# A change to a kernel

A Trainium2 kernel in Tile. Each change is traced through the code before it is run; then its result is given, and at the end why.

## The reference

~~~python
import jax, jax.numpy as jnp
from jax import lax
import numpy as np
D_MODEL = 1024
BATCH = 1
SEQ = 512
DEPTH = 2
CHUNK = 64
N_MIXERS = 2
HEAD_SIZE = 64
N_HEADS = D_MODEL // HEAD_SIZE
D_FF = 4 * D_MODEL
CONV_WIDTH = 3
D_DECAY_LORA = 64
D_AAA_LORA = 64
D_MV_LORA = 32
D_GATE_LORA = 160
N_CONV_LAYERS = (DEPTH + 1) // 2
N_RWKV_LAYERS = DEPTH // 2
N_VRES = max(N_RWKV_LAYERS - 1, 0)
N_MOD = 6
NORM_EPS = 1e-6
GN_EPS = 64e-5
kernel_name = "hybrid_shortconv_rwkv7_adaln_encoder"
def _rmsnorm(x, g):
    x32 = x.astype(jnp.float32)
    y = x32 * lax.rsqrt(jnp.mean(x32 * x32, axis=-1, keepdims=True) + NORM_EPS)
    return (y * g.astype(jnp.float32)).astype(x.dtype)
def _modulate(h, shift, scale):
    return h * (1 + scale[:, None, :]) + shift[:, None, :]
def _short_conv_mixer(h, w_in, conv_w, w_out):
    bch = h @ w_in
    b_gate, c_gate, hv = jnp.split(bch, 3, axis=-1)
    u = c_gate * hv
    conv = lax.conv_general_dilated(
        u, conv_w[:, None, :], window_strides=(1,),
        padding=[(CONV_WIDTH - 1, 0)],
        dimension_numbers=('NWC', 'WIO', 'NWC'),
        feature_group_count=D_MODEL)
    return (b_gate * conv) @ w_out
def _wkv7_scan(r, w, k, v, a, b):
    bsz, seq = r.shape[0], r.shape[1]
    def to_chunks(t):
        return t.transpose(1, 0, 2, 3).reshape(seq // CHUNK, CHUNK, bsz, N_HEADS, HEAD_SIZE)
    def frame_step(state, inp):
        r_t, w_t, k_t, v_t, a_t, b_t = inp
        sa = jnp.einsum('bhvk,bhk->bhv', state, a_t)
        state = (state * w_t[:, :, None, :]
                 + sa[..., None] * b_t[:, :, None, :]
                 + v_t[..., None] * k_t[:, :, None, :])
        y_t = jnp.einsum('bhvk,bhk->bhv', state, r_t)
        return state, y_t
    def chunk_step(state, inp_chunk):
        return lax.scan(frame_step, state, inp_chunk)
    s0 = jnp.zeros((bsz, N_HEADS, HEAD_SIZE, HEAD_SIZE), jnp.float32)
    inputs = (to_chunks(r), to_chunks(w), to_chunks(k), to_chunks(v), to_chunks(a), to_chunks(b))
    _, y = lax.scan(chunk_step, s0, inputs)
    return y.reshape(seq, bsz, N_HEADS, HEAD_SIZE).transpose(1, 0, 2, 3)
def _rwkv7_mixer(h, v_first, vres, mu, w_rkv, w_o, w0, w1, w2, a0, a1, a2,
                 g1, g2, k_k, k_a, r_k, ln_w, ln_b):
    bsz, seq, d = h.shape
    h_prev = jnp.pad(h, ((0, 0), (1, 0), (0, 0)))[:, :-1]
    xx = h_prev - h
    xr, xw, xk, xv, xa, xg = h[None] + xx[None] * mu[:, None, None, :]
    r, k, v = jnp.einsum('nbsd,nde->nbse', jnp.stack([xr, xk, xv]), w_rkv)
    w = -jax.nn.softplus(-(w0 + jnp.tanh(xw @ w1) @ w2)) - 0.5
    a = jax.nn.sigmoid(a0 + (xa @ a1) @ a2)
    g = jax.nn.sigmoid(xg @ g1) @ g2
    if vres is None:
        v_first = v
    else:
        v0, v1, v2 = vres
        v = v + (v_first - v) * jax.nn.sigmoid(v0 + (xv @ v1) @ v2)
    def heads(t):
        return t.reshape(bsz, seq, N_HEADS, HEAD_SIZE).astype(jnp.float32)
    kk = heads(k * k_k)
    kk = kk / jnp.maximum(jnp.sqrt(jnp.sum(kk * kk, axis=-1, keepdims=True)), 1e-12)
    k = k * (1 + (a - 1) * k_a)
    rh, kh, vh, ah = heads(r), heads(k), heads(v), heads(a)
    decay = jnp.exp(-jnp.exp(heads(w)))
    y = _wkv7_scan(rh, decay, kh, vh, -kk, kk * ah)
    mean = jnp.mean(y, axis=-1, keepdims=True)
    var = jnp.mean(jnp.square(y - mean), axis=-1, keepdims=True)
    y = (y - mean) * lax.rsqrt(var + GN_EPS)
    y = y * ln_w.reshape(N_HEADS, HEAD_SIZE) + ln_b.reshape(N_HEADS, HEAD_SIZE)
    bonus = jnp.sum(rh * kh * r_k, axis=-1, keepdims=True) * vh
    out = ((y + bonus).reshape(bsz, seq, d).astype(h.dtype) * g) @ w_o
    return out, v_first
def setup_inputs(seed: int = 0) -> dict:
    key = jax.random.key(seed)
    ks = iter(jax.random.split(key, 40))
    D = D_MODEL
    nrm = lambda shape, s: jax.random.normal(next(ks), shape, jnp.float32) * s
    uni = lambda shape, lo, hi: jax.random.uniform(next(ks), shape, jnp.float32, lo, hi)
    NC, NR, NV = N_CONV_LAYERS, N_RWKV_LAYERS, N_VRES
    return {
        "x": nrm((BATCH, SEQ, D), 1.0),
        "c": nrm((BATCH, D), 1.0),
        "norm_g": 1.0 + nrm((DEPTH, 2, D), 0.05),
        "final_g": 1.0 + nrm((D,), 0.05),
        "ada_w": nrm((DEPTH, D, N_MOD * D), 0.5 * D ** -0.5),
        "ada_b": nrm((DEPTH, N_MOD * D), 0.02),
        "conv_w_in": nrm((NC, D, 3 * D), D ** -0.5),
        "conv_w": nrm((NC, CONV_WIDTH, D), CONV_WIDTH ** -0.5),
        "conv_w_out": nrm((NC, D, D), D ** -0.5),
        "rw_mu": uni((NR, 6, D), 0.0, 1.0),
        "rw_w_rkv": nrm((NR, 3, D, D), D ** -0.5),
        "rw_w_o": nrm((NR, D, D), D ** -0.5),
        "rw_w0": uni((NR, D), -6.5, -1.5),
        "rw_w1": nrm((NR, D, D_DECAY_LORA), D ** -0.5),
        "rw_w2": nrm((NR, D_DECAY_LORA, D), 0.1 * D_DECAY_LORA ** -0.5),
        "rw_a0": nrm((NR, D), 0.1),
        "rw_a1": nrm((NR, D, D_AAA_LORA), D ** -0.5),
        "rw_a2": nrm((NR, D_AAA_LORA, D), 0.1 * D_AAA_LORA ** -0.5),
        "rw_g1": nrm((NR, D, D_GATE_LORA), D ** -0.5),
        "rw_g2": nrm((NR, D_GATE_LORA, D), D_GATE_LORA ** -0.5),
        "rw_k_k": 0.85 + nrm((NR, D), 0.05),
        "rw_k_a": 1.0 + nrm((NR, D), 0.05),
        "rw_r_k": nrm((NR, N_HEADS, HEAD_SIZE), 0.1),
        "rw_ln_w": 1.0 + nrm((NR, D), 0.05),
        "rw_ln_b": nrm((NR, D), 0.02),
        "rw_v0": 1.0 + nrm((NV, D), 0.1),
        "rw_v1": nrm((NV, D, D_MV_LORA), D ** -0.5),
        "rw_v2": nrm((NV, D_MV_LORA, D), 0.1 * D_MV_LORA ** -0.5),
        "mlp_w1": nrm((DEPTH, D, D_FF), D ** -0.5),
        "mlp_w2": nrm((DEPTH, D_FF, D), D_FF ** -0.5),
    }
def reference(x, c, norm_g, final_g, ada_w, ada_b, conv_w_in, conv_w, conv_w_out,
              rw_mu, rw_w_rkv, rw_w_o, rw_w0, rw_w1, rw_w2, rw_a0, rw_a1, rw_a2,
              rw_g1, rw_g2, rw_k_k, rw_k_a, rw_r_k, rw_ln_w, rw_ln_b,
              rw_v0, rw_v1, rw_v2, mlp_w1, mlp_w2):
    c_act = jax.nn.silu(c)
    v_first = None
    for i in range(DEPTH):
        mod = c_act @ ada_w[i] + ada_b[i]
        sh1, sc1, gt1, sh2, sc2, gt2 = jnp.split(mod, N_MOD, axis=-1)
        h = _modulate(_rmsnorm(x, norm_g[i, 0]), sh1, sc1)
        j = i // N_MIXERS
        if i % N_MIXERS == 0:
            y = _short_conv_mixer(h, conv_w_in[j], conv_w[j], conv_w_out[j])
        else:
            vres = None if v_first is None else (rw_v0[j - 1], rw_v1[j - 1], rw_v2[j - 1])
            y, v_first = _rwkv7_mixer(
                h, v_first, vres, rw_mu[j], rw_w_rkv[j], rw_w_o[j], rw_w0[j], rw_w1[j],
                rw_w2[j], rw_a0[j], rw_a1[j], rw_a2[j], rw_g1[j], rw_g2[j], rw_k_k[j],
                rw_k_a[j], rw_r_k[j], rw_ln_w[j], rw_ln_b[j])
        x = x + gt1[:, None, :] * y
        h = _modulate(_rmsnorm(x, norm_g[i, 1]), sh2, sc2)
        x = x + gt2[:, None, :] * (jnp.square(jax.nn.relu(h @ mlp_w1[i])) @ mlp_w2[i])
    return _rmsnorm(x, final_g)
_drawn_inputs = setup_inputs
def setup_inputs(seed=0):
    import zlib
    import numpy as np
    out = dict(_drawn_inputs(seed))
    spreads = {}
    factors = {'rw_w1': 8.0,
     'rw_w2': 8.0,
     'rw_a0': 8.0,
     'rw_a1': 8.0,
     'rw_a2': 8.0,
     'rw_k_k': 3.521,
     'rw_k_a': 3.091,
     'rw_ln_w': 8.0,
     'rw_ln_b': 29.266}
    for name, (base, spread) in spreads.items():
        noise = np.random.default_rng([zlib.crc32(name.encode()), seed]).standard_normal(out[name].shape)
        drawn = base * np.exp(spread * noise) if base else spread * noise
        out[name] = __import__('jax').numpy.asarray(drawn.astype(out[name].dtype))
    for name, factor in factors.items():
        out[name] = (out[name] * factor).astype(out[name].dtype)
    return out
~~~

## The kernel

This version passes the check below. Parts that the changes do not touch are left out, as marked.

~~~python
import math
from contextlib import ExitStack
import concourse.bass as bass
import concourse.tile as tile
from concourse import mybir
from concourse.masks import make_identity
from concourse._compat import with_exitstack
F32 = mybir.dt.float32
F32R = mybir.dt.float32r
AF = mybir.ActivationFunctionType
ALU = mybir.AluOpType
PSUM = bass.MemoryType.PSUM
DRAM = bass.MemoryType.DRAM
P = 128
D = 1024
T = 512
KB = D // P
NFF = 4
C0 = math.exp(-0.5)
NBIG, NTMP, NRAW, NCV = 36, 8, 2, 3
# ... lines 21 to 26 stand in the diff
    ["ng00", "ng01", "ng10", "ng11", "fg"]
    + [f"ab{l}{v}" for l in range(2) for v in range(6)]
    + ["cw0", "cw1", "cw2"] + [f"mu{i}" for i in range(6)]
    + ["w0", "a0", "kk", "ka", "rk", "lnw", "lnb"])}
NVEC = len(VEC)
@with_exitstack
def trunk(ctx: ExitStack, tc: tile.TileContext, x_in, vec_in, c_in, ada0, ada, cin_a, wmain,
          l1_in, g1_in, l2_in, g2_in, out, stop=None):
    nc = tc.nc
    V, A, G, PE = nc.vector, nc.scalar, nc.gpsimd, nc.tensor
    const = ctx.enter_context(tc.tile_pool(name="const", bufs=1))
    ps = ctx.enter_context(tc.tile_pool(name="ps", bufs=8, space=PSUM))
    dram = ctx.enter_context(tc.tile_pool(name="dram", bufs=1, space=DRAM))
# ... lines 40 to 44 left out
    def bank(shape=(P, T)):
        return ps.tile(list(shape), F32, tag="ps", name=f"ps{uid()}")
    def sm(shape, bufs=2):
        return const.tile(list(shape), F32, tag="s" + "_".join(map(str, shape)), name=f"sm{uid()}", bufs=bufs)
    def big(shape=(P, 2, T), dt=F32R):
        return pool.tile(list(shape), dt, tag="b", name=f"b{uid()}", bufs=NBIG)
    def wtile(shape):
        return pool.tile(list(shape), F32R, tag="w", name=f"w{uid()}", bufs=2 * NCV)
    def tmp(dt=F32):
        return pool.tile([P, T], dt, tag="t", name=f"t{uid()}", bufs=NTMP)
    def pair():
        t = big()
        return t[:, 0], t[:, 1]
    def blocks():
        t = [big(dt=F32) for _ in range(KB // 2)]
        return [t[k // 2][:, k % 2] for k in range(KB)]
    x = blocks()
    vec = const.tile([P, NVEC * KB], F32, name="vec")
    cb = big((P, D), F32)
    junk = big((P, D), F32)
    cr, cs = (big((P, D), F32)[0:1] for _ in range(2))
# ... lines 66 to 69 left out
    def vv(n, k=None):
        o = VEC[n] * KB
        return vec[:, o:o + KB] if k is None else vec[:, o + k:o + k + 1]
    ident = const.tile([P, P], F32, name="ident")
# ... lines 74 to 86 left out
    wst = dict(raw={}, cv={}, nraw=0, ncv=0, pos=0, behind=None)
    NW = wmain.shape[0]
    def split(dst_hi, dst_lo, src, eng=None):
        A.copy(dst_hi, src)
        return (eng or V).tensor_tensor(dst_lo, src, dst_hi.bitcast(F32), op=ALU.subtract)
# ... lines 92 to 102 left out
    def w_conv(upto, spare=False):
        while wst["ncv"] < min(upto, NW):
            i = wst["ncv"]
            w_raw(i + 1)
            hi, lo = ((big if spare else wtile)((P, KB, P)) for _ in range(2))
            wst["last"] = split(hi, lo, wst["raw"].pop(i), G if spare else None)
            wst["cv"][i] = (hi, lo)
            wst["ncv"] += 1
    def w_take(n):
        i = wst["pos"]
        wst["pos"] += n
        w_conv(i + n)
        return [wst["cv"].pop(i + q) for q in range(n)]
    def w_ahead():
        w_conv(wst["pos"] + NCV - 1)
        w_raw(wst["pos"] + NCV - 1 + NRAW - 1)
    FULL = slice(0, T)
    HALVES = [slice(0, T // 2), slice(T // 2, T)]
    def passes(dst, whi, wlo, ahi, alo, start, stop):
        PE.matmul(dst, whi, ahi, start=start, stop=False)
        PE.matmul(dst, whi, alo, start=False, stop=False)
        return PE.matmul(dst, wlo, ahi, start=False, stop=stop)
    def linear(n, acts, norm=None):
        ws = w_take(n)
        pt = [bank() for _ in range(n)]
        for sl in HALVES if norm else (FULL,):
            for k in range(KB):
                if norm and sl.start:
                    norm.block(k, sl)
                hi, lo = acts[k]
                for i in range(n):
                    passes(pt[i][:, sl], ws[i][0][:, k, :], ws[i][1][:, k, :], hi[:, sl], lo[:, sl],
                           k == 0, k == KB - 1)
                if norm and sl.start == 0 and k == KCHAIN:
                    norm.chain(HALVES[1])
        w_ahead()
        return pt
# ... lines 140 to 145 left out
        for _ in range(n):
# ... lines 147 to 168 left out
    def rstd_bcast(acc, sl):
        n = (sl.stop - sl.start) // P
        pt = bank((P, n))
# ... lines 172 to 180 left out
        pb = bank((P, n * P))
        PE.matmul(pb, ones, dg[:, :n, :], start=True, stop=True)
        return pb
    def h_block(k, sl, pb, g, sh, hi, lo=None):
# ... lines 185 to 190 left out
    class Norm:
        def __init__(self, l, s, acc, split_h=True):
            self.l, self.s, self.acc, self.split_h, self.h, self.pb = l, s, acc, split_h, None, {}
        def chain(self, sl):
            l, s = self.l, self.s
            if self.h is None:
                self.g = const.tile([P, KB], F32, name=f"gs{l}{s}")
                V.scalar_tensor_tensor(self.g, mods[l, 3 * s + 1], 1.0, vv(f"ng{l}{s}"), op0=ALU.add, op1=ALU.mult)
                self.h = [pair() for _ in range(KB)] if self.split_h else blocks()
            self.pb[sl.start] = rstd_bcast(self.acc, sl)
# ... lines 201 to 208 left out
    class FinalNorm:
        def __init__(self, acc):
            self.acc = acc
        def chain(self, sl):
            self.pb = rstd_bcast(self.acc, sl)
# ... lines 214 to 238 left out
        pt = [bank() for _ in range(n)]
# ... lines 240 to 274 left out
    def keep_warm(n, after=None):
        for _ in range(n):
# ... lines 277 to 293 left out
    with tc.manual_schedule(engines={mybir.EngineType.PE, mybir.EngineType.DVE, mybir.EngineType.Activation}):
        A.activation(cs, cr, AF.Sigmoid)
        V.tensor_tensor(cs, cr, cs, op=ALU.mult)
# ... lines 297 to 313 left out
        A.activation(sd, pm, AF.Sqrt, scale=1.0 / D, bias=epsn)
        V.reciprocal(sd, sd)
        pb = bank()
# ... lines 317 to 325 left out
        for k in range(KB):
# ... lines 327 to 331 left out
            whi, wlo = w
# ... lines 333 to 347 left out
    for j in range(KB):
        pc, pv, pg = [pts[3 * j + i] if 3 * j + i < NPRE else linear(1, h)[0] for i in range(3)]
# ... lines 350 to 352 left out
        V.tensor_tensor(u, cs, pv, op=ALU.mult)
        t = tmp()
        A.activation(t, u, AF.Identity, scale=vv("cw2", j))
        V.scalar_tensor_tensor(t[:, 1:], u[:, :T - 1], vv("cw1", j), t[:, 1:], op0=ALU.mult, op1=ALU.add)
        V.scalar_tensor_tensor(t[:, 2:], u[:, :T - 2], vv("cw0", j), t[:, 2:], op0=ALU.mult, op1=ALU.add)
        V.tensor_tensor(t, t, pg, op=ALU.mult)
# ... lines 359 to 366 left out
    blk = const.tile([P, P], F32, name="blk")
# ... lines 368 to 375 left out
        G.affine_select(out=mk[:, i], in_=mk[:, i], pattern=[[1, P]], compare_op=op, fill=0.0, base=0,
                        channel_multiplier=-1)
# ... lines 378 to 386 left out
    def mix(n, k, sl, hi=None, lo=None, eng=None, split_now=True, eng_u=None):
        w = sl.stop - sl.start
        o = int(sl.start == 0)
        t = tmp()
        if eng_u is not None:
            eng_u.tensor_scalar(t[:, :w], h[k][:, sl], omu[:, n, k:k + 1], None, op0=ALU.mult)
        else:
            A.activation(t[:, :w], h[k][:, sl], AF.Identity, scale=omu[:, n, k:k + 1])
        def rest():
            V.scalar_tensor_tensor(t[:, o:w], h[k][:, sl.start + o - 1:sl.stop - 1], vv(f"mu{n}", k), t[:, o:w],
                                   op0=ALU.mult, op1=ALU.add)
            if hi is None:
                return t
            split(hi[:, sl], lo[:, sl], t[:, :w], eng)
        return rest() if split_now else rest
    class Mixed(Norm):
# ... lines 403 to 405 left out
        def start(self, k, sl):
            if not self.xk:
                h[:] = self.h
                self.xk.extend(pair() for _ in range(KB))
            super().start(k, sl)
            return mix(2, k, sl, *self.xk[k], eng=G, split_now=False, eng_u=(V, None)[k % 2])
# ... lines 412 to 415 left out
    NCH = T // 64
    xs = dram.tile([P, KB, T], F32, name="xs")
    for k in range(KB):
        nc.sync.dma_start(xs[:, k], x[k])
    def load(*srcs):
        t = big(dt=F32).rearrange("p a b -> p (a b)")
        for r0, src in srcs:
            nc.sync.dma_start(t[r0:r0 + src.shape[0], :src.shape[1]], src)
        return t
    def narrow(src, reps):
        t = big((P, KB, P), F32)
        n = src.shape[1] // KB
# ... lines 428 to 442 stand in the diff
                PE.matmul(kkps[:, b, j, :], sq[:, b * P:(b + 1) * P], blk[:, 0:P:64], start=True, stop=True)
        late.append(norms)
    def flush(n):
# ... lines 446 to 452 stand in the diff
            n, k = steps[mixed_n[0]]
# ... lines 454 to 533 stand in the diff
            PE.matmul(pw, w2h[:, ms], wa, start=True, stop=False)
# ... lines 535 to 568 stand in the diff
            V.tensor_tensor(bt, bt, ei, op=ALU.mult)
            V.scalar_tensor_tensor(bt, al, -1.0, bt, op0=ALU.mult, op1=ALU.mult)
            al3 = al.rearrange("p (c t) -> p c t", t=64)
            V.tensor_tensor(al3[:, :, 1:], al3[:, :, 1:], e3[:, :, :63], op=ALU.mult)
            G.tensor_tensor(m, m, ei, op=ALU.mult)
            V.tensor_tensor(kt, kt, m, op=ALU.mult)
        def chunk_matrix(j):
            al, bt = ar[j][:, 0], kb[j][:, 1]
            pab = bank((P, NCH, 64))
            for c in range(NCH):
                for hh in range(2):
                    hr, cs = slice(64 * hh, 64 * hh + 64), slice(64 * c, 64 * c + 64)
                    PE.matmul(pab[hr, c], bt[hr, cs], al[hr, cs], start=True, stop=True)
# ... lines 582 to 600 stand in the diff
            X = big((P, 32, 32), F32)
            nc.sync.dma_start(X, sc1[:, 32 * q:32 * q + 32, 32 * q:32 * q + 32])
            Xs.append(X)
        s1u = sc1.rearrange("(g u r) s t -> s r g u t", r=2, g=4)
        s2u = sc2.rearrange("q (g u r) s t -> q s r g u t", r=2, g=4)
        for g in range(4):
            for par in range(2):
                o = 64 * par
                G.memset(TT[g][o + 32:o + 64, :, 0:32], 0.0)
                nc.sync.dma_start(TT[g][o:o + 32, :, 32:], s1u[0:32, par, g, :, 32:])
        tms = [tmp() for _ in range(3)]
        def substitute(t, after):
            for eng, q, c0, c1, tm in ((V, 0, 0, 32, tms[0]), (V, 1, 0, 24, tms[1]), (G, 1, 24, 32, tms[2])):
                X, c0 = Xs[q], max(c0, t + 1)
                if c0 < c1:
                    w = c1 - c0
                    tv = tm[:, :t * w].rearrange("p (s c) -> p s c", c=w)
                    m = eng.tensor_tensor(tv, X[:, :t, t:t + 1].broadcast_to([P, t, w]),
                                          X[:, t:t + 1, c0:c1].broadcast_to([P, t, w]), op=ALU.mult)
                    if after is not None and eng is V:
                        behind(m, after)
                    eng.tensor_tensor(X[:, :t, c0:c1], X[:, :t, c0:c1], tv, op=ALU.add)
        def inverted():
            for q in range(2):
                X = Xs[q]
                G.memset(X.rearrange("p s t -> p (s t)")[:, 0:1024:33], 1.0)
# ... lines 627 to 631 left out
        def rows_of(hh, other=False):
            o = 64 * (hh ^ other)
            return slice(o, o + 64)
        cuts = [slice(64 * c, 64 * c + 64) for c in range(NCH)]
        He, Arb, BK, SV, pY = {}, {}, {}, {}, {}
        ob = [None] * KB
        gate = [rm]
        def held(ins):
            behind(ins, gate[0])
        def begin(g):
            for hh in range(2):
                BK[g, hh] = big((P, 2, NCH, 64), F32)
                SV[g, hh] = big((P, 2, NCH, 64), F32)
                held(G.memset(SV[g, hh][rows_of(hh), :, 0], 0.0))
            Arb[g] = big((P, 2, NCH, 64), F32)
            if g:
                even(g)
        def even(g):
# ... lines 650 to 673 stand in the diff
            pw = bank((P, 16, 32))
            for u in range(16):
                for o in (0, 64):
                    PE.matmul(pw[o + 32:o + 64, u], TT[g][o:o + 32, u, 32:], T1[o:o + 32, u], start=True, stop=True)
            W1 = tmp().rearrange("p (u t) -> p u t", t=32)
            for o in (0, 64):
                A.copy(W1[o + 32:o + 64], pw[o + 32:o + 64])
            yield 1.0
            pt = bank((P, 16, 32))
            for u in range(16):
                for o in (0, 64):
                    PE.matmul(pt[o:o + 32, u], W1[o + 32:o + 64, u], TT[g][o + 32:o + 64, u, 32:], start=True, stop=True)
            for o in (0, 64):
                A.copy(TT[g][o:o + 32, :, 32:], pt[o:o + 32])
            yield 1.0
        def turned(j, n, src):
            g, p = j // 2, j % 2
            pt = bank((P, 4, P))
            for b in range(4):
                if n < 2:
                    PE.transpose(out=pt[:, b], in_=src[:, b * P:(b + 1) * P], identity=ident)
                else:
                    PE.matmul(pt[:, b], src[:, b * P:(b + 1) * P], cen, start=True, stop=True)
            st = tmp().rearrange("p (b f) -> p b f", f=P)
            A.copy(st, pt)
            for hh in range(2):
                dst = (BK if n < 2 else SV)[g, hh][rows_of(hh, n > 0), p].rearrange("p (b r) f -> p b r f", r=2)
                for par in range(2):
                    held(nc.sync.dma_start(dst[:, :, par], st[rows_of(par), :, 64 * hh:64 * hh + 64]))
        def rotated(j, n, src):
            g, p = j // 2, j % 2
            st = tmp()
            V.transpose(st, src)
            st = st.rearrange("p (c r f) -> p c r f", r=2, f=32)
            for hh in range(2):
                o = rows_of(hh, n > 0).start
                for r in range(2):
                    for a in range(2):
# ... lines 712 to 727 stand in the diff
                        r = rows_of(hh)
                        PE.matmul(prb[r, c], bt[r, cuts[c]], H[hh][r, 1, cuts[c]], start=True, stop=True)
                    if c % 4 == 3:
                        yield 0.85
                held(V.tensor_tensor(Arb[g][:, p], prb, mask[:, 1].unsqueeze(1).broadcast_to([P, NCH, 64]),
                                     op=ALU.mult))
                for q in range(2):
                    pk = bank((P, 4, 2, 64))
                    for c in range(4):
                        for hh in range(2):
                            r = rows_of(hh)
                            cs = cuts[4 * q + c]
                            PE.matmul(pk[rows_of(hh, True), c], kt[r, cs], H[hh][r, :, cs], start=True, stop=True)
                        if c % 2:
                            yield 0.67
                    for hh in range(2):
                        o = rows_of(hh, True)
                        dst = H[hh][o].rearrange("p n (c t) -> p n c t", t=64)[:, :, 4 * q:4 * q + 4]
                        V.tensor_tensor(dst, pk[o].rearrange("p c n t -> p n c t"),
                                        mask[o].unsqueeze(2).broadcast_to([64, 2, 4, 64]), op=ALU.mult)
                kbv = kb[j].rearrange("p n (c t) -> p n c t", t=64)
                (V if g else G).tensor_tensor(kbv, kbv, eend[g][:, p].unsqueeze(1).unsqueeze(3).broadcast_to([P, 2, NCH, 64]),
                                op=ALU.mult)
            for p in range(2):
                j = 2 * g + p
# ... lines 753 to 764 stand in the diff
            if c == 0:
                for p in range(2):
                    pY[js[p]] = bank()
            pt = bank((P, 4, 2, 64))
            for p in range(2):
                for hh in range(2):
                    PE.matmul(pt[rows_of(hh), 0, p], H(p, hh)[:, 0, cuts[c]], SV[g, hh][:, p, c], start=True, stop=True)
            W = pool.tile([P, 2, 64], F32, tag="wc", name=f"wc{uid()}", bufs=2)
            wc = V.tensor_copy(W, pt[:, 0])
            if c == 0:
                gate[0] = wc
            UV = pool.tile([P, 2, 2, 64], F32, tag="uv", name=f"uv{uid()}", bufs=3)
            for hh in range(2):
                o = rows_of(hh, True)
                behind(A.copy(UV[o, hh], SV[g, hh][o, :, c]), wc)
                if 0 < c < NCH - 1:
                    r = rows_of(hh)
                    G.tensor_tensor(SV[g, hh][r, :, c + 1], SV[g, hh][r, :, c],
                                    eend[g][r, :, c:c + 1].broadcast_to([64, 2, 64]), op=ALU.mult)
# ... lines 784 to 786 left out
            for p in range(2):
                for hh in range(2):
                    r = rows_of(hh)
                    PE.matmul(pt[r, 1, p], TT[g][r, 8 * p + c], W[r, p], start=True, stop=True)
            V.tensor_copy(UV[0:64, 0], pt[0:64, 1])
            A.copy(UV[64:, 1], pt[64:, 1])
            fill(budget[1])
            if c < NCH - 1:
                for p in range(2):
                    for hh in range(2):
                        PE.matmul(pt[rows_of(hh), 2, p], BK[g, hh][:, p, c], UV[:, hh, p], start=True, stop=True)
# ... lines 798 to 809 left out
        def post(g):
# ... lines 811 to 818 left out
            for p in range(2):
                for b in range(4):
                    PE.matmul(pv[:, b, p], sqs[p][:, b * P:(b + 1) * P], blk[:, 0:P:64], start=True, stop=True)
            sd = const.tile([P, 4, 2, 2], F32, name=f"sd{g}")
            A.activation(sd, pv, AF.Sqrt, bias=epsg)
            V.reciprocal(sd, sd)
            for p in range(2):
                A.copy(sqs[p].rearrange("p (b h m) -> p b h m", b=4, h=2),
                       sd[:, :, p].unsqueeze(3).broadcast_to([P, 4, 2, 64]))
            yield 2.0
            yield 1.5
            for p in range(2):
                j = 2 * g + p
                pb = bank()
                for b in range(4):
                    PE.transpose(out=pb[:, b * P:(b + 1) * P], in_=sqs[p][:, b * P:(b + 1) * P], identity=ident)
                yw = sqs[p]
                A.activation(yw, pY[j], AF.Identity, scale=vv("lnw", j))
                V.tensor_tensor(yw, yw, pb, op=ALU.mult)
                V.scalar_tensor_tensor(yw, yw, vv("lnb", j), vt[j], op0=ALU.add, op1=ALU.add)
                V.tensor_tensor(yw, yw, gts[p], op=ALU.mult)
                ob[j] = pair()
                split(*ob[j], yw)
                yield 0.6
        def o_part(g, nxt=None):
            ws = w_take(2)
            gt = mods[1, 2]
            def mm(pt, m, sl):
                for i in range(2):
                    hi, lo = ob[2 * g + i]
                    passes(pt[:, sl], ws[i][0][:, m], ws[i][1][:, m], hi[:, sl], lo[:, sl], i == 0, i == 1)
            fin = nxt is not None
            for m in range(KB - NLAST * fin):
                pt = bank()
                mm(pt, m, FULL)
                residual(pt, m, FULL, gt)
                if fin:
                    add_sq(nxt.acc, m, FULL)
                yield 1.3
            if fin:
                last_tiles(lambda pt, i, sl: mm(pt, KB - NLAST + i, sl), gt, nxt)
            else:
                w_conv(wst["pos"] + 2)
# ... lines 862 to 867 stand in the diff
                left[0] += budget
                while left[0] > 0:
                    c = next(gn, None)
                    if c is None:
                        return
                    left[0] -= c
# ... lines 874 to 902 stand in the diff
            fill(1e9)
        filler([post(NG - 1), o_part(NG - 2)])(1e9)
    n11 = Norm(1, 1, new_acc())
    filler([o_part(NG - 1, n11)])(1e9)
    if stop == "rwkv":
        return dump()
    fin = mlp(1, n11, lambda acc: FinalNorm(acc))
    fin.chain(HALVES[1])
# ... lines 911 to 915 left out
def _layout(inp):
# ... lines 917 to 919 left out
    d["x"] = f("x")[0].T.reshape(KB, P, T).transpose(1, 0, 2).reshape(P, KB * T)
    d["c"] = f("c")
    vs = {"ng00": f("norm_g")[0, 0], "ng01": f("norm_g")[0, 1], "ng10": f("norm_g")[1, 0],
          "ng11": f("norm_g")[1, 1], "fg": f("final_g"),
          "w0": f("rw_w0")[0], "a0": f("rw_a0")[0], "kk": f("rw_k_k")[0], "ka": f("rw_k_a")[0],
          "rk": f("rw_r_k")[0].reshape(-1), "lnw": f("rw_ln_w")[0], "lnb": f("rw_ln_b")[0]}
    for l in range(2):
        for v in range(6):
            vs[f"ab{l}{v}"] = f("ada_b")[l, v * D:(v + 1) * D]
# ... lines 929 to 932 left out
    d["vec"] = np.concatenate([vs[n].reshape(KB, P).T for n in VEC], axis=1)
    aw = f("ada_w").transpose(0, 2, 1).reshape(2, 6, KB, P, D)
    d["ada0"] = aw[0, 0:2].transpose(1, 0, 2, 3)
    d["ada"] = np.concatenate([aw[0, 2:].reshape(4 * KB, P, D), aw[1].reshape(6 * KB, P, D)])
    def cols(w):
        m = w.shape[1] // P
        return w.reshape(KB, P, m, P).transpose(2, 1, 0, 3).reshape(m, P, KB * P)
    ci = cols(f("conv_w_in")[0])
# ... lines 941 to 943 left out
    tiles = order[NPRE:]
    tiles += list(cols(f("conv_w_out")[0]))
    def mlp(l):
        up = cols(f("mlp_w1")[l])
        r = []
        for q in range(NFF):
            r += list(up[q * KB:(q + 1) * KB])
            r += list(cols(f("mlp_w2")[l, q * D:(q + 1) * D]))
# ... lines 952 to 958 stand in the diff
    d["l1"] = np.concatenate([f(n)[0].reshape(KB, P, 64).transpose(1, 0, 2).reshape(P, KB * 64) for n in ("rw_w1", "rw_a1")], 1)
    g1v = f("rw_g1")[0].reshape(KB, P, 160).transpose(1, 0, 2)
    d["g1"] = np.concatenate([g1v[:, :, :P].reshape(P, KB * P), g1v[:, :, P:].reshape(P, KB * 32)], 1)
    d["l2"] = np.concatenate([f("rw_w2")[0], f("rw_a2")[0]], 0)
    d["g2"] = f("rw_g2")[0]
    return {k: np.ascontiguousarray(d[k]) for k in _INS}
def kernel(**inputs):
    import numpy as _np
    import concourse.bacc as _bacc
    from concourse.bass_utils import run_bass_kernel_spmd as _run
    nc = _bacc.Bacc("TRN2", target_bir_lowering=False, num_devices=1)
    arrays, args = {}, []
    for n, a in _layout(inputs).items():
        arrays[f"in_{n}"] = a
        args.append(nc.dram_tensor(f"in_{n}", a.shape, mybir.dt.from_np(a.dtype), kind="ExternalInput").ap())
    args.append(nc.dram_tensor("out_0", (P, KB * T), F32, kind="ExternalOutput").ap())
# ... lines 975 to 978 left out
    return _np.ascontiguousarray(o.reshape(P, KB, T).transpose(2, 1, 0).reshape(1, T, D))
~~~

## The check

Each version is built for the chip and then run in the instruction-level simulator with its race detector on. The run must end, and the outputs must be finite and agree with the reference within bounds. A version can fail by a data race, a semaphore race, a deadlock, NaN or inf, wrong values, a read of memory that it has not written, or a refusal by the build. The simulator fills memory that was never written with NaN and refuses most reads of bytes that still belong to an earlier tile. Tile gives a tile its slot at its first write; tiles of one tag take their slots in the order in which the code first writes them, while other ready work may be reordered; a deadlock over slots is found when the kernel is built.

## Change 1, to the kernel above

~~~diff
--- before.py
+++ after.py
@@ -21,6 +21,7 @@
 NPRE, NLAST, NFIRST, KCHAIN = 7, 3, 3, 2
 NAHEAD, JINV, NWARM = 3, 1, 3
 MANUAL = {mybir.EngineType.PE}
+NKEY, RORDER = 5, (4, 5, 6, 7, 0, 1, 2, 3)
 NORM_EPS = 1e-6
 GN_EPS = 64e-5
 VEC = {n: i for i, n in enumerate(
@@ -428,15 +429,17 @@
         for r in range(reps):
             nc.sync.dma_start(t[:, :, r * n:(r + 1) * n], src.rearrange("p (k m) -> p k m", m=n))
         return t
-    kb = []
+    kb, ar = {}, {}
     kkps = bank((P, 4, KB, 2))
-    last = [None]
-    late = []
+    rn = const.tile([P, 4, KB, 2], F32, name="rn")
+    late, nkey = [], [0]
     def key(pt):
-        j = len(kb)
-        kb.append(big(dt=F32))
+        j = nkey[0]
+        nkey[0] += 1
+        if j not in kb:
+            kb[j] = big(dt=F32)
         A.copy(kb[j][:, 0], pt)
-        sq = kb[j][:, 1]
+        sq = ar[j][:, 0] if j in ar else kb[j][:, 1]
         A.activation(sq, pt, AF.Square, scale=vv("kk", j))
         def norms():
             for b in range(4):
@@ -446,7 +449,13 @@
         while late and n:
             late.pop(0)()
             n -= 1
-    steps = [(n, k) for n in (5, 1, 4) for k in range(KB)]
+    def inv_norms(j0, j1):
+        flush(KB)
+        r = rn[:, :, j0:j1]
+        A.activation(r, kkps[:, :, j0:j1], AF.Sqrt)
+        V.tensor_scalar(r, r, 1e-12, None, op0=ALU.max)
+        V.reciprocal(r, r)
+    steps = [(n, k) for n in (1, 4, 5) for k in range(KB)]
     mixed, mixed_n = {}, [0]
     def mix_ahead(upto):
         while mixed_n[0] < min(upto, len(steps)):
@@ -454,80 +463,47 @@
             mixed[n, k] = mix(n, k, FULL)
             mixed_n[0] += 1
     def lora_step(n, k, outs):
-        mix_ahead(steps.index((n, k)) + 1 + NAHEAD)
+        i = steps.index((n, k))
+        mix_ahead(min(i + 1 + NAHEAD, KB * (i // KB + 1 + (n == 1))))
         t = mixed.pop((n, k))
         for pt, w in outs:
             PE.matmul(pt, w[:, k], t, start=k == 0, stop=k == KB - 1)
     def key_tile():
-        mix_ahead(mixed_n[0] + 1)
         key(linear(1, n10.xk)[0])
-    wl = {5: [narrow(g1_in[:, :D], 1), narrow(g1_in[:, D:], 4)],
-          1: [narrow(l1_in[:, :KB * 64], 2)], 4: [narrow(l1_in[:, KB * 64:], 2)]}
+    wl = {1: [narrow(l1_in[:, :KB * 64], 2)], 4: [narrow(l1_in[:, KB * 64:], 2)]}
     pts = linear(NFIRST, n10.xk, n10)
-    g2r, g3r = load((0, g2_in[0:P])), load(*((32 * r, g2_in[P:160]) for r in range(3)))
     w2r, a2r = (load((0, l2_in[64 * i:64 * i + 64]), (64, l2_in[64 * i:64 * i + 64])) for i in range(2))
     mix_ahead(NAHEAD)
     for pt in pts:
         key(pt)
     gs = dram.tile([P, KB, T], F32, name="gs")
+    sp = dram.tile([KB // 2, 2, P, 2 * T], F32, name="sp")
     with tc.manual_schedule(engines=MANUAL):
-        outs = [(bank(), w) for w in wl[5]]
-        for k in range(KB):
-            if k % 4 == 0:
-                key_tile()
-            lora_step(5, k, outs)
-        (pga, _), (pgb, _) = outs
-        gahl, gb3 = pair(), tmp(F32R)
-        gt_ = tmp()
-        A.activation(gt_, pga, AF.Sigmoid)
-        split(*gahl, gt_)
-        gt_ = tmp()
-        A.activation(gt_[0:96], pgb[0:96], AF.Sigmoid)
-        A.copy(gb3[0:96], gt_[0:96])
-        V.tensor_tensor(gb3[32:64], gt_[32:64], gb3[32:64].bitcast(F32), op=ALU.subtract)
-        g2h, g2l, g3 = big((P, D)), big((P, D)), big((P, D))
-        split(g2h, g2l, g2r)
-        A.copy(g3[0:96], g3r[0:96])
-        V.tensor_tensor(g3[64:96], g3r[64:96], g3[64:96].bitcast(F32), op=ALU.subtract)
         w2h, a2h, l2l = big((P, D)), big((P, D)), big((P, D))
         A.copy(w2h, w2r)
         A.copy(a2h, a2r)
         V.tensor_tensor(l2l[0:64], w2r[0:64], w2h[0:64].bitcast(F32), op=ALU.subtract)
         V.tensor_tensor(l2l[64:], a2r[64:], a2h[64:].bitcast(F32), op=ALU.subtract)
-        lora, xr = {}, []
+        lora = {}
+        wahl = big()
+        wa, aa = wahl[:, 0], wahl[:, 1]
         for n in (1, 4):
             lora[n] = bank()
             for k in range(KB):
-                if (n, k) in ((1, 0), (1, 4), (4, 0)):
+                lora_step(n, k, [(lora[n], wl[n][0])])
+                if k % 2:
+                    flush(1)
+                if k == 3 and nkey[0] < NKEY:
                     key_tile()
-                lora_step(n, k, [(lora[n], wl[n][0])])
-                if n == 4:
-                    flush(1)
-                if n == 4:
-                    xr.append(pair())
-                    mix(0, k, FULL, *xr[k])
-        flush(KB)
-        rn = const.tile([P, 4, KB, 2], F32, name="rn")
-        A.activation(rn, kkps, AF.Sqrt)
-        V.tensor_scalar(rn, rn, 1e-12, None, op0=ALU.max)
-        V.reciprocal(rn, rn)
-        wahl = big()
-        wa, aa = wahl[:, 0], wahl[:, 1]
-        wt = tmp()
-        A.activation(wt, lora[1], AF.Tanh)
-        A.copy(wa, wt)
-        V.tensor_tensor(wa[64:], wt[64:], wa[64:].bitcast(F32), op=ALU.subtract)
+            if n == 1:
+                wt = tmp()
+                A.activation(wt, lora[1], AF.Tanh)
+                A.copy(wa, wt)
+                V.tensor_tensor(wa[64:], wt[64:], wa[64:].bitcast(F32), op=ALU.subtract)
         A.copy(aa, lora[4])
         V.tensor_tensor(aa[0:64], lora[4][0:64], aa[0:64].bitcast(F32), op=ALU.subtract)
-        for j in range(KB):
-            ms = slice(j * P, (j + 1) * P)
-            pg = bank()
-            passes(pg, g2h[:, ms], g2l[:, ms], *gahl, True, False)
-            PE.matmul(pg, g3[0:96, ms], gb3[0:96], start=False, stop=True)
-            gt_ = tmp()
-            V.tensor_copy(gt_, pg)
-            nc.sync.dma_start(gs[:, j], gt_)
-        ar = []
+        flush(KB)
+        wl[5] = [narrow(g1_in[:, :D], 1), narrow(g1_in[:, D:], 4)]
         for j in range(KB):
             ms = slice(j * P, (j + 1) * P)
             pw, pa = bank(), bank()
@@ -535,34 +511,37 @@
             PE.matmul(pw, l2l[0:64, ms], wa[0:64], start=False, stop=True)
             PE.matmul(pa, a2h[:, ms], aa, start=True, stop=False)
             PE.matmul(pa, l2l[64:, ms], aa[64:], start=False, stop=True)
-            ar.append(big(dt=F32))
+            ar[j] = big(dt=F32)
+            if j not in kb:
+                kb[j] = big(dt=F32)
             A.activation(ar[j][:, 1], pw, AF.Sigmoid, bias=vv("w0", j))
             sg = A.activation(kb[j][:, 1], pa, AF.Sigmoid, bias=vv("a0", j))
-            if j == KB // 2 - 1:
-                pr = linear(1, xr)[0]
+            if j == 3:
+                key_tile()
+        inv_norms(0, NKEY)
         eend = [const.tile([P, 2, NCH], F32, name=f"eend{g}") for g in range(KB // 2)]
         sc1 = dram.tile([P, 64, 64], F32, name="sc1")
         sc2 = dram.tile([2, P, 32, 32], F32, name="sc2")
-        xv = [pair() for _ in range(KB)]
-        rbs = []
+        rbs = {}
         def repeat_norms(j):
-            if j < KB:
-                rbs.append(tmp())
-                A.copy(rbs[-1].rearrange("p (b h m) -> p b h m", b=4, h=2),
-                       rn[:, :, j, :].unsqueeze(3).broadcast_to([P, 4, 2, 64]))
-        def scaled(j):
+            rbs[j] = tmp()
+            A.copy(rbs[j].rearrange("p (b h m) -> p b h m", b=4, h=2),
+                   rn[:, :, j, :].unsqueeze(3).broadcast_to([P, 4, 2, 64]))
+        def scaled(j, ahead=True):
             al, e, kt, bt = ar[j][:, 0], ar[j][:, 1], kb[j][:, 0], kb[j][:, 1]
+            if j not in rbs:
+                repeat_norms(j)
             V.tensor_tensor_scan(e, cmask, e, 0.0, op0=ALU.mult, op1=ALU.add)
             ei = tmp()
             behind(A.activation(ei, e, AF.Exp, scale=C0), sg)
             A.activation(e, e, AF.Exp, scale=-C0)
             e3 = e.rearrange("p (c t) -> p c t", t=64)
             A.copy(eend[j // 2][:, j % 2], e3[:, :, 63])
-            rb = rbs.pop(0)
             pb = bank()
             for b in range(4):
-                PE.transpose(out=pb[:, b * P:(b + 1) * P], in_=rb[:, b * P:(b + 1) * P], identity=ident)
-            repeat_norms(j + 1)
+                PE.transpose(out=pb[:, b * P:(b + 1) * P], in_=rbs[j][:, b * P:(b + 1) * P], identity=ident)
+            if ahead:
+                repeat_norms(j + 1)
             V.scalar_tensor_tensor(al, kt, vv("kk", j), pb, op0=ALU.mult, op1=ALU.mult)
             m = tmp()
             A.activation(m, bt, AF.Identity, scale=vv("ka", j), bias=oka[:, j:j + 1])
@@ -582,19 +561,68 @@
             ab = tmp().rearrange("p (c t) -> p c t", t=64)
             V.tensor_tensor(ab, pab, mask[:, 0].unsqueeze(1).broadcast_to([P, NCH, 64]), op=ALU.mult)
             nc.sync.dma_start(sc1.rearrange("(j g r) s t -> (r s) j g t", j=KB, r=2)[:, j], ab)
-        repeat_norms(0)
-        nxv = 0
+        outs = [(bank(), w) for w in wl[5]]
+        g2r, g3r = load((0, g2_in[0:P])), load(*((32 * r, g2_in[P:160]) for r in range(3)))
+        g2h, g2l, g3 = big((P, D)), big((P, D)), big((P, D))
+        split(g2h, g2l, g2r)
+        A.copy(g3[0:96], g3r[0:96])
+        V.tensor_tensor(g3[64:96], g3r[64:96], g3[64:96].bitcast(F32), op=ALU.subtract)
+        scaled(0)
+        key_tile()
+        scaled(1)
+        chunk_matrix(0)
+        key_tile()
+        flush(KB)
+        scaled(2)
+        chunk_matrix(1)
+        mix_ahead(2 * KB + NAHEAD)
+        inv_norms(NKEY, KB)
+        xr = []
+        for k in range(KB):
+            lora_step(5, k, outs)
+            xr.append(pair())
+            mix(0, k, FULL, *xr[k], eng=G)
+            if k in (2, 6):
+                scaled(3 + k // 4)
+                chunk_matrix(2 + k // 4)
+        (pga, _), (pgb, _) = outs
+        gahl, gb3 = pair(), tmp(F32R)
+        gt_ = tmp()
+        A.activation(gt_, pga, AF.Sigmoid)
+        split(*gahl, gt_)
+        gt_ = tmp()
+        A.activation(gt_[0:96], pgb[0:96], AF.Sigmoid)
+        A.copy(gb3[0:96], gt_[0:96])
+        V.tensor_tensor(gb3[32:64], gt_[32:64], gb3[32:64].bitcast(F32), op=ALU.subtract)
+        nr = [0]
+        def r_tile():
+            j = RORDER[nr[0]]
+            nr[0] += 1
+            pr = linear(1, xr)[0]
+            return j, V.tensor_tensor(ar[j][:, 1], ar[j][:, 1], pr, op=ALU.mult)
+        def spill(j):
+            for i, t in enumerate((kb[j], ar[j])):
+                nc.sync.dma_start(sp[j - KB // 2, i], t.rearrange("p n t -> p (n t)"))
+        scaled(5)
+        chunk_matrix(4)
+        j, _ = r_tile()
         for j in range(KB):
-            scaled(j)
-            rj = pr
-            pr = linear(1, xr if j + 1 < KB else xv)[0]
-            rm = V.tensor_tensor(ar[j][:, 1], ar[j][:, 1], rj, op=ALU.mult)
-            while nxv < KB and nxv < (j + 1) * 1.3:
-                mix(3, nxv, FULL, *xv[nxv], eng=G)
-                nxv += 1
-            if j:
-                chunk_matrix(j - 1)
-        chunk_matrix(KB - 1)
+            ms = slice(j * P, (j + 1) * P)
+            pg = bank()
+            passes(pg, g2h[:, ms], g2l[:, ms], *gahl, True, False)
+            PE.matmul(pg, g3[0:96, ms], gb3[0:96], start=False, stop=True)
+            gt_ = tmp()
+            A.copy(gt_, pg)
+            nc.sync.dma_start(gs[:, j], gt_)
+            if j == 3:
+                scaled(6)
+                chunk_matrix(5)
+        spill(4)
+        scaled(7, False)
+        chunk_matrix(6)
+        j, rm = r_tile()
+        spill(j)
+        chunk_matrix(7)
         TT = [big((P, 16, 64), F32) for _ in range(4)]
         Xs = []
         for q in range(2):
@@ -650,24 +678,65 @@
             for p in range(2):
                 j = 2 * g + p
                 He[j] = big(dt=F32)
-                held(nc.sync.dma_start(He[j][0:64], ar[j][0:64]))
+                if g < KB // 4:
+                    held(nc.sync.dma_start(He[j][0:64], ar[j][0:64]))
+                    continue
+                held(nc.sync.dma_start(He[j][0:64].rearrange("p n t -> p (n t)"), sp[j - KB // 2, 1, 0:64]))
+                kb[j], ar[j] = big(dt=F32), big(dt=F32)
+                for i, t in enumerate((kb[j], ar[j])):
+                    held(nc.sync.dma_start(t.rearrange("p n t -> p (n t)"), sp[j - KB // 2, i]))
         even(0)
-        vt = blocks()
         t = 30
         work = lambda t: 150 + t * (31 - t) if t > 0 else 0
         total, done = sum(map(work, range(31))), 0
-        for j in range(KB):
-            if j:
-                pr = linear(1, xv)[0]
-            gate[0] = A.copy(vt[j], pr)
+        xv = []
+        for i in range(2, KB):
+            j, rm = r_tile()
+            gate[0] = rm
+            if j >= KB // 2:
+                spill(j)
             after = wst["last"]
-            while t > 0 and j >= JINV and done + work(t) / 2 < total * (j - JINV + 1) / (7 - JINV):
+            while t > 0 and done + work(t) / 2 < total * (i - 1) / (KB - 2):
                 substitute(t, after)
                 after = None
                 done += work(t)
                 t -= 1
                 if t == 0:
                     inverted()
+            while i >= 4 and len(xv) < (i - 3) * 2:
+                xv.append(pair())
+                mix(3, len(xv) - 1, FULL, *xv[-1], eng=G)
+        even(0)
+        vt, bo = {}, {}
+        def v_tile(j):
+            w_conv(wst["pos"] + 1)
+            (whi, wlo), = w_take(1)
+            pt = bank()
+            for k in range(KB):
+                passes(pt, whi[:, k, :], wlo[:, k, :], *xv[k], k == 0, k == KB - 1)
+                yield 0.65
+            w_ahead()
+            if j % 2 == 0:
+                t = big(dt=F32)
+                vt[j], vt[j + 1] = t[:, 0], t[:, 1]
+            held(A.copy(vt[j], pt))
+        def v_tiles(g):
+            j = 2 * g
+            yield from v_tile(j)
+            second = v_tile(j + 1)
+            for i in range(3):
+                yield next(second)
+            turned(j, 2, vt[j])
+            yield 0.9
+            yield from second
+            yield 0.3
+            turned(j + 1, 2, vt[j + 1])
+            yield 0.9
+            for j in (j, j + 1):
+                pbn = bank()
+                PE.matmul(pbn, blk, bo.pop(j), start=True, stop=True)
+                V.tensor_tensor(vt[j], vt[j], pbn, op=ALU.mult)
+                yield 0.86
         def inverse_level(g):
             T1 = tmp().rearrange("p (u t) -> p u t", t=32)
             V.transpose(T1, TT[g][:, :, 0:32])
@@ -712,16 +781,12 @@
                         held(nc.sync.dma_start(BK[g, hh][o + 32 * r:o + 32 * r + 32, p, :, 32 * a:32 * a + 32],
                                                st[64 * hh + 32 * a:64 * hh + 32 * a + 32, :, r]))
         def prestage(g):
-            bos = []
             for p in range(2):
                 j = 2 * g + p
                 al, rt, kt, bt = ar[j][:, 0], ar[j][:, 1], kb[j][:, 0], kb[j][:, 1]
                 H = He[j], ar[j]
-                bo = tmp()
-                bos.append(bo)
-                V.scalar_tensor_tensor(bo, rt, vv("rk", j), kt, op0=ALU.mult, op1=ALU.mult)
-                turned(j, 2, vt[j])
-                yield 0.9
+                bo[j] = tmp()
+                V.scalar_tensor_tensor(bo[j], rt, vv("rk", j), kt, op0=ALU.mult, op1=ALU.mult)
                 prb = bank((P, NCH, 64))
                 for c in range(NCH):
                     for hh in range(2):
@@ -753,12 +818,6 @@
                 for n in range(2):
                     (rotated if g else turned)(j, n, kb[j][:, 1 - n])
                     yield 0.2 if g else 0.6
-            for p in range(2):
-                j = 2 * g + p
-                pbn = bank()
-                PE.matmul(pbn, blk, bos[p], start=True, stop=True)
-                V.tensor_tensor(vt[j], vt[j], pbn, op=ALU.mult)
-                yield 0.86
         def step(g, c, fill, budget, ready):
             js = (2 * g, 2 * g + 1)
             H = lambda p, hh: He[js[p]] if hh == 0 else ar[js[p]]
@@ -862,6 +921,16 @@
         def chain(*gens):
             for gn in gens:
                 yield from gn
+        def merge(a, ca, b, cb):
+            at, live = [0.0, 0.0], [a, b]
+            while live[0] or live[1]:
+                i = 0 if live[1] is None or live[0] and at[0] / ca <= at[1] / cb else 1
+                c = next(live[i], None)
+                if c is None:
+                    live[i] = None
+                else:
+                    at[i] += c
+                    yield c
         def filler(gens):
             gn, left = chain(*gens), [0.0]
             def fill(budget):
@@ -874,29 +943,29 @@
             return fill
         NG = KB // 2
         begin(0)
-        filler([prestage(0), inverse_level(0)])(1e9)
+        filler([prestage(0), v_tiles(0), inverse_level(0)])(1e9)
+        def x_back():
+            x[:] = blocks()
+            for k in range(KB):
+                held(nc.sync.dma_start(x[k], xs[:, k]))
+            yield 0
         for g in range(NG):
-            cost, gens = 0.0, []
-            if g == 0:
-                gens += [inverse_level(i) for i in range(1, NG)]
-                cost += 6.0
+            gens, cost = [], 0.0
             if g:
-                gens += [post(g - 1)]
+                gens.append(post(g - 1))
                 cost += 4.7
             if g + 1 < NG:
-                gens += [prestage(g + 1)]
-                cost += 14.6
-            if g == NG - 1:
+                gens = [merge(chain(*gens, inverse_level(g + 1), prestage(g + 1)), cost + 3.5 + 9.6, v_tiles(g + 1), 14.0)]
+                cost += 3.5 + 9.6 + 14.0
+                if g == NG - 2:
+                    gens.append(x_back())
+            else:
                 gens += [o_part(0), o_part(1)]
                 cost += 20.8
             fill = filler(gens)
             def ready():
                 if g + 1 < NG:
                     begin(g + 1)
-                if g == NG - 2:
-                    x[:] = blocks()
-                    for k in range(KB):
-                        held(nc.sync.dma_start(x[k], xs[:, k]))
             f = cost / NCH / 2.5
             for c in range(NCH):
                 step(g, c, fill, (f, f, 0.5 * f), ready)
@@ -952,7 +1021,8 @@
         return r
     tiles += mlp(0)
     for i in (1, 0, 2):
-        tiles += list(cols(f("rw_w_rkv")[0, i]))
+        w = cols(f("rw_w_rkv")[0, i])
+        tiles += [w[j] for j in (RORDER if i == 0 else range(KB))]
     tiles += list(f("rw_w_o")[0].reshape(KB, P, D))
     tiles += mlp(1)
     d["wmain"] = np.stack(tiles)
~~~

### Trace

**Step 1. Hunks in order.**
- Constants: `NKEY, RORDER = 5, (4, 5, 6, 7, 0, 1, 2, 3)`.
- `kb`, `ar` become dicts; `rn` moves up; `key` counts with `nkey` and puts its squares in `ar[j][:, 0]` or `kb[j][:, 1]`.
- `inv_norms(j0, j1)` flushes, then takes inverse norms of a slice of `kkps`; `steps` order becomes 1, 4, 5.
- The lora order changes; the g path moves later; `sp` (DRAM, [4, 2, P, 1024]) is new; key tiles are spread out.
- The w/a loop makes `ar[j]`, and `kb[j]` if missing, with one `key_tile()` at j == 3.
- `scaled`/`chunk_matrix` interleave with the g lora; `r_tile` follows RORDER; `spill` writes `sp`.
- `even(g)` reloads from `sp` for g >= 2; the r loop, `v_tile`, `v_tiles`, `bo` are new.
- `prestage` loses its v part; `merge` and `x_back` are new; the group loop changes.
- The host reorders the r weight tiles.

**Step 2. Weight order.** Does the r stream match? The host emits `w[j] for j in RORDER` for i == 0, and `r_tile` uses `j = RORDER[nr[0]]`. The k tiles are all taken before the first r tile: three in `pts`, then five `key_tile()` calls (n=1 k=3, n=4 k=3, w/a loop j=3, two beside `scaled`). That is eight; r takes eight (4, 5, then i = 2..7), v takes eight. The order k, r, v agrees with `(1, 0, 2)`.

**Step 3. Key counting.** `pts` gives keys 0, 1, 2. At n=1, k=3 `nkey` is 3 < 5, so key 3; at n=4, k=3 it is 4 < 5, so key 4. `ar` is empty throughout, so each uses `sq = kb[j][:, 1]`. The queued `norms` closures run by `flush(1)`, and `flush(KB)` before `wl[5]` would run any still left. Are the squares of 0..4 consumed before the w/a loop overwrites `kb[j][:, 1]`? Yes: that `flush(KB)` precedes the loop in the code.

**Step 4. The w/a loop by hand.** j=0: `ar[0]` made, `kb[0]` exists, sigmoid of a goes into `kb[0][:, 1]`. j=1, 2 are alike. j=3: the same, then `key_tile()` with `nkey` = 5. So `key` works on index 5. `5 not in kb`, so `kb[5]=big`. `ar` holds 0..3, so `sq = ar[j][:, 0] if j in ar else kb[j][:, 1]` picks `kb[5][:, 1]`. The Square is written there and `norms` is only appended to `late`.

j=4: `ar[4]`; `kb[4][:, 1]` gets its sigmoid. j=5: `if j not in kb` is false, so the tile is kept, and `A.activation(kb[j][:, 1], pa, AF.Sigmoid, ...)` writes over the queued squares.

Is there a flush between? `linear` as printed calls `w_take`, `passes`, `w_ahead`, and with `norm` None no chain; `key` only appends; the loop has no flush. The first one is inside `inv_norms(0, NKEY)`, after j=7. There `PE.matmul(kkps[:, b, j, :], sq[...], blk[:, 0:P:64], ...)` reads `kb[5][:, 1]`, which holds sigmoid(a). Tile orders that read after the latest write in program order, so it is no race: it is a well-ordered read of the wrong data.

**Step 5. Does anything restore index 5?** Keys 6 and 7 come later, when `ar` has all eight, so they use `ar[6][:, 0]` and `ar[7][:, 0]`, and `flush(KB)` runs before `scaled(6)` rewrites them; those two are right. `kkps` for 5 is never recomputed. `inv_norms(NKEY, KB)` turns it into `rn[:, :, 5]`, and `scaled(5)` multiplies `al = kt * kk * pb` by it. Heads 10 and 11 get a wrong key norm.

**Step 6. How large is the error?** The true sum is over 64 squares of k*k_k, with k_k about 0.85*3.521 = 3, so roughly 400 to 600. The sum now taken is of 64 sigmoids, about 32. So the normalised kk has squared length near 14 instead of 1. The recurrence `state*w + sa*b` with a = -kk, b = kk*a is a near-contraction for unit kk. Here the rank-one term adds in energy about 14*7/64 = 1.5 per step, while w stays mostly near 0.9 to 1 (w0 in -6.5..-1.5). The amplitude grows by perhaps 0.2 to 0.3 nats a step, over 512 steps.

Overflow of fp32 is at 88 nats; the squares in `post` overflow at about 44, which needs only 0.09 a step. An inf square in a matmul with the zeros of `blk` gives inf*0 = NaN, and the output projection spreads NaN over all channels of the token. Inf or NaN is therefore the likely form; merely finite wrong values would need the growth to be far weaker.

**Step 7. Double `even(0)`.** The first call, still in place, copies `ar[0]`, `ar[1]` before r is multiplied in (r tiles 0 and 1 come at i = 4 and 5). The second replaces `He[0]`, `He[1]` after the loop. The first pair is written and never read: wasteful, harmless to values.

**Step 8. Spill and reload.** `spill(j)` writes `sp[j - 4, i]` after r is in and after `chunk_matrix(j)` has been issued: 4 and 5 around the g loop, 6 and 7 at i = 2, 3. `even(2)`, `even(3)` read `sp[j - KB // 2, 1, 0:64]` and both tiles. Shapes [P, 1024] agree, and the writes come first under the same tile.

**Step 9. `bo` and `merge`.** Does `bo.pop(j)` come before `bo[j] = tmp()`? v_tiles pops near 12.3 of 14; prestage sets the second `bo` about 8 into 13.1. Progress is kept proportional, so it is set first.

**Step 10. Slots.** Around the g weights, tag "b" holds h 4, xk 8, kb 8, ar 8, wl 2, g2 5: about 35 of 36, with xk freed by key 7 before `xr` needs 8. It is tight, but no cycle shows. In PSUM, `kkps` ends at the second `inv_norms`, before `outs` is first written.

**Step 11. Weighing.** The certain fault is the deferred norm of key 5 reading sigmoid(a) in `kb[5][:, 1]`, on every schedule. The build should succeed and nothing races. The forecast is an exploding state in heads 10 and 11, seen as inf or NaN; finite wrong values are second, a slot deadlock third.

Verdict before the run: it produces NaN or inf (chance of passing: 4 in 100).

### Result

The version produced NaN or inf.

~~~text
NonfiniteError: ps1190_7537 has 562 nonfinite elements, 6.8603515625%
~~~

## Trying a fix

Step 4 finds the fault: key 5's squares are lost before their norms are queued on TensorE. The message's 562 elements at 6.8603515625% imply 8192, the size of `pt[0:64, 1]`; likely the state of step 6 overflowing in `ps1190_7537`. The flush must precede j=5's sigmoid.

~~~diff
--- before.py
+++ after.py
@@ -519,4 +519,5 @@
             if j == 3:
                 key_tile()
+                flush(KB)
         inv_norms(0, NKEY)
         eend = [const.tile([P, 2, NCH], F32, name=f"eend{g}") for g in range(KB // 2)]
~~~

The norm matmuls of key 5 now stand before the sigmoid of j == 5 in program order, so that write waits for their read and `kkps` gets the true sums. Keys 6 and 7 square into `ar` and are flushed before `scaled(6)`. No tile is added; TensorE only waits for one Square, which needs nothing later from it. The remaining risk is a second value fault in the spill, reload or v path that the overflow hid. Chance of passing: 87 in 100.

The patched version passed the check.

The run confirms that flushing key 5 inside the loop lets this input pass; the patched version was not run on a chip. It cures the fault and gives up a deferral: the norm matmuls now stand on TensorE before those of j == 4 and wait for the Square. The printed lines show no second place to mend. That `pt[0:64, 1]` is the tile named stays unproven, since `pt[64:, 1]` has the same size.

## Why change 1 failed

A queued closure reads its buffer as it stands when the closure is called, not when it is appended; the printed `late.append(norms)` and `flush` show this. Before the change, every key was done and `flush(KB)` had run ahead of the w/a loop that rewrites `kb[j][:, 1]`. The failing version would compute the same wrong norm on a chip; it was not run there.

The trace in hindsight. The cause was reached, and the passing run bears it out; step 4 decided it. Step 8 is loose in "around the g loop": `spill(4)` and `spill(5)` both follow that loop; only `r_tile` for 4 precedes it. Step 9 is slightly off in "near 12.3 of 14": 8 x 0.65 + 3 x 0.65 + 0.9 + 5 x 0.65 + 0.3 + 0.9 gives 12.5. Its 13.1 holds only where no `post` is merged, otherwise the total is 17.8. Its "about 8" is false: it takes 3.5 for `inverse_level` from the printed cost, but that generator yields 1.0 twice, so the second `bo` is set at 2.0 + 2 x 0.85 + 4 x 0.67, about 6.4, or about 11.1 of 17.8 with `post`. The order still holds. Step 6's growth was an estimate, and its route through the squares in `post` is not what the tile size suggests: 8192 elements fit a read in `step`, likely earlier. The first result settles inf or NaN over finite wrong values, and that the build succeeds. The runs of the failing and the patched version also settle step 10's slot doubt.

To carry over. When work is deferred in a queue and calls are moved between loops, list for each queued closure the buffer it will read and find the next write to that buffer before the next flush, here key 5's squares against the sigmoid at j = 5.
